# A change to a kernel

A Trainium2 kernel in Tile. Each change is traced through the code before it is run; then its result is given, and at the end why.

## The inputs

From the reference program:

~~~python
D_MODEL = 1024
BATCH = 1
SEQ = 1024
DEPTH = 1
D_FF = 2816
SSM_WIDTH = 512
SSM_GROUP = 16
SSM_GROUPS = SSM_WIDTH // SSM_GROUP
SSM_STATE = 64
DT_MIN = 1e-3
DT_MAX = 1e-1
ATT_HEADS = 8
ATT_HEAD_DIM = 64
ATT_WIDTH = ATT_HEADS * ATT_HEAD_DIM
GRID_W = 64
WIN_H = 8
WIN_W = 16
IN_COLS = SSM_WIDTH + 3 * ATT_WIDTH + 2 * D_MODEL
SPLITS = (SSM_WIDTH,
          SSM_WIDTH + ATT_WIDTH,
          SSM_WIDTH + 2 * ATT_WIDTH,
          SSM_WIDTH + 3 * ATT_WIDTH,
          SSM_WIDTH + 3 * ATT_WIDTH + D_MODEL)
EPS = 1e-6
NEG_INF = -1e30
kernel_name = "hybrid_s5_natten_macaron_encoder"
~~~

The reference program's inputs, by name, type and shape:

~~~text
x: float32 [1, 1024, 1024]
ffn1_norm: float32 [1, 1024]
ffn1_w_gate: float32 [1, 1024, 2816]
ffn1_w_up: float32 [1, 1024, 2816]
ffn1_w_down: float32 [1, 2816, 1024]
mix_norm: float32 [1, 1024]
w_in: float32 [1, 1024, 4096]
ssm_a_re_fwd: float32 [1, 32, 64]
ssm_a_im_fwd: float32 [1, 32, 64]
ssm_log_dt_fwd: float32 [1, 32]
ssm_b_re_fwd: float32 [1, 32, 64, 16]
ssm_b_im_fwd: float32 [1, 32, 64, 16]
ssm_c_re_fwd: float32 [1, 32, 16, 64]
ssm_c_im_fwd: float32 [1, 32, 16, 64]
ssm_a_re_bwd: float32 [1, 32, 64]
ssm_a_im_bwd: float32 [1, 32, 64]
ssm_log_dt_bwd: float32 [1, 32]
ssm_b_re_bwd: float32 [1, 32, 64, 16]
ssm_b_im_bwd: float32 [1, 32, 64, 16]
ssm_c_re_bwd: float32 [1, 32, 16, 64]
ssm_c_im_bwd: float32 [1, 32, 16, 64]
ssm_d: float32 [1, 512]
ssm_w_glu: float32 [1, 512, 512]
ssm_b_glu: float32 [1, 512]
att_rpb: float32 [1, 8, 15, 31]
w_branch_ssm: float32 [1, 512, 1024]
w_branch_att: float32 [1, 512, 1024]
w_out: float32 [1, 1024, 1024]
ffn2_norm: float32 [1, 1024]
ffn2_w_gate: float32 [1, 1024, 2816]
ffn2_w_up: float32 [1, 1024, 2816]
ffn2_w_down: float32 [1, 2816, 1024]
final_norm: float32 [1024]
~~~

## The kernel

This version passes the check below. Parts that the changes do not touch are left out, as marked.

~~~python
import itertools
import math
import concourse.bass as bass
import concourse.tile as tile
from concourse import mybir
F32 = mybir.dt.float32
F32R = mybir.dt.float32r
I32 = mybir.dt.int32
AF = mybir.ActivationFunctionType
ALU = mybir.AluOpType
PSUM = bass.MemoryType.PSUM
DRAM = bass.MemoryType.DRAM
P = 128
KD = 8
NT = 1024
HALF = 512
NF = 22
EPS = 1e-6
BIG = 1e30
G1, GM, G2, GF, DS, BG = 0, 8, 16, 24, 32, 36
NVEC = 40
# ... lines 22 to 29 left out
def hs(half):
    return slice(half * HALF, half * HALF + HALF)
RAWS, PARTS = 4, 8
FILLED, ACT, TAIL = 7, 26, 3
NP = NF // 2
FIRST = (1, 2, 6, 7, 5, 4, 3)
THEN = (1, 6, 2, 7, 5, 4, 3)
class Weights:
    def __init__(self, nc, pool):
        self.nc, self.pool = nc, pool
        self.raws, self.loaded, self.live = [], 0, 0
        self.units, self.split, self.at = [], 0, 0
        self.tiles, self.parts, self.pairs, self.jobs = {}, {}, {}, {}
    def plan(self, src):
        self.units.append(("u", len(self.raws)))
        self.raws.append(src)
    def plan_half(self, src):
        self.units.append(("h", len(self.raws)))
        self.raws.append(src)
    def plan_pairs(self, pairs, order, later=None):
        for p, q in order:
            if p not in self.pairs:
# ... lines 52 to 77 stand in the diff
            n = src.shape[1]
            raw = self.pool.tile([P, 1024], F32, tag="wr", name="wr", bufs=RAWS)
            self.nc.sync.dma_start(out=raw[:, :n], in_=src)
            self.tiles[self.loaded] = raw
            self.loaded += 1
            self.live += 1
    def drop(self, i):
        del self.tiles[i]
        self.live -= 1
    def blocks(self, p):
        st = self.pairs[p]
        if "S" in st:
            return
# ... lines 91 to 98 stand in the diff
            i = u[1]
            self.load(i + 1)
            raw = self.tiles[i]
            n = self.raws[i].shape[1]
            hi, lo = (self.pool.tile([P, 1024], F32R, tag="wp", name="wp", bufs=PARTS) for _ in (0, 1))
            cuts = [0, P, n] if self.split < 2 else [0, n]
            for a, b in zip(cuts, cuts[1:]):
                nc.scalar.copy(hi[:, a:b], raw[:, a:b])
                nc.vector.tensor_tensor(
                    out=lo[:, a:b], in0=raw[:, a:b], in1=hi[:, a:b].bitcast(F32), op=ALU.subtract
                )
            self.parts[self.split] = (hi, lo)
            self.drop(i)
        else:
            if u[0] == "h":
                i = u[1]
                self.load(i + 1)
                src = self.tiles[i][:, :HALF]
            else:
# ... lines 118 to 120 left out
                src = st["S"][q]
            t = self.pool.tile([P, 1024], F32R, tag="wp", name="wp", bufs=PARTS)
            hi, lo = t[:, :HALF], t[:, HALF:]
            nc.scalar.copy(hi, src)
            nc.vector.tensor_tensor(out=lo, in0=src, in1=hi.bitcast(F32), op=ALU.subtract)
            self.parts[self.split] = (hi, lo)
            if u[0] == "h":
                self.drop(i)
            else:
                for i, left in st["left"].items():
                    if q in left:
                        left.remove(q)
                        if not left:
                            self.drop(st["raw"] + i)
        if self.split in self.jobs:
            self.job(*self.jobs.pop(self.split))
        self.split += 1
        self.load(len(self.raws))
        if u[0] == "p":
            for v in self.units[self.split : self.split + 3]:
                if v[0] == "p" and self.loaded >= self.pairs[v[1]]["raw"] + 2:
                    self.blocks(v[1])
    def cost(self, i):
        return 2 if self.units[i][0] == "u" else 1
    def prepare(self, upto):
        while self.split < min(upto, len(self.units)):
            self.prepare_one()
    def fill(self, parts):
        while self.split < len(self.units):
            if sum(self.cost(i) for i in range(self.at - 1, self.split + 1)) > parts:
                break
            self.prepare_one()
    def next(self, ahead=2):
        if ahead is not None:
            self.prepare(self.at + 1 + ahead)
        got = self.parts.pop(self.at)
        self.at += 1
        return got
class Body:
# ... lines 160 to 163 left out
    def bank(self, name="ps"):
# ... lines 165 to 168 left out
    def square_add(self, st, h, eng=None, sl=WHOLE):
        nc, n = self.nc, h.shape[1]
        if "acc" not in st:
            st["acc"] = self.const.tile([P, HALF], F32, tag="acc", name="acc", bufs=2)
            nc.scalar.activation(out=st["acc"][:, sl], in_=h, func=AF.Square)
        else:
            sq = self.const.tile([P, HALF], F32, tag="sq", name="sq", bufs=2)
            nc.scalar.activation(out=sq[:, :n], in_=h, func=AF.Square)
            acc = st["acc"][:, sl]
# ... lines 178 to 186 left out
    def rstd(self, st, half, then=None, n=HALF, keep=True, at=0):
        nc = self.nc
        ps, m = self.bank(), n // P
        for t in range(m):
            self.mm(ps[:, 2 * t : 2 * t + 2], st["acc"][:, at + t * P : at + t * P + P], self.ones[:, 0:2])
        new = lambda x: self.const.tile([P, 8], F32, tag=x, name=x, bufs=2)
        y = self.rt[half] = new("rt")
# ... lines 194 to 200 left out
        def spread():
            ps = self.bank()
            self.mm(ps[:, :n], self.ones, diag[:, :n])
            if keep:
                self.rs[half] = self.const.tile([P, HALF], F32, tag="rs", name="rs", bufs=2)
                nc.scalar.copy(self.rs[half][:, :n], ps[:, :n])
            if then:
                then(self.rs[half] if keep else ps)
        self.defer(1, spread)
    def enter(self, h, k, half, gcol, u, pool, tag):
# ... lines 211 to 214 left out
        g = self.vecs[:, gcol + k : gcol + k + 1]
        nc.scalar.activation(out=hi, in_=h[k][half], func=AF.Copy, scale=g)
        nc.vector.scalar_tensor_tensor(
            out=lo, in0=h[k][half], scalar=g, in1=hi.bitcast(F32), op0=ALU.mult, op1=ALU.subtract
        )
        u[0][k][half], u[1][k][half] = hi, lo
    def new_u(self):
        return [[None, None] for _ in range(KD)], [[None, None] for _ in range(KD)]
    def defer(self, n, fn):
        self.later.append([n, fn])
    def poke(self):
        for item in list(self.later):
            item[0] -= 1
            if item[0] <= 0:
                self.later.remove(item)
                item[1]()
    def split(self, hi, lo, x):
        self.nc.scalar.copy(hi, x)
        self.nc.vector.tensor_tensor(out=lo, in0=x, in1=hi.bitcast(F32), op=ALU.subtract)
    def normed(self, h, gcol, u, place):
# ... lines 235 to 238 left out
        def done(d, half):
            if order[half]:
                parts(order[half][-1], half)
            order[half].append(d)
            self.square_add(sts[half], h[d][half], nc.vector)
            if len(order[half]) == KD:
# ... lines 245 to 247 left out
    def passes(self, banks, w, cols, xh, xl, ks, halves=(0, 1), first=True, last=True):
        wh, wl = w
        n = len(ks)
        for part, xs in ((wh, (xh, xl)), (wl, (xh,))):
            for i, k in enumerate(ks):
                for j, x in enumerate(xs):
                    for half in halves:
                        st = first and part is wh and i == 0 and j == 0
                        sp = last and part is wl and i == n - 1
                        self.mm(banks[half], part[:, cols(i)], x[k][half], st, sp)
                        yield
    def run(self, gen):
        for _ in gen:
            pass
    def plan_ffn(self, W, name, wg, wu, wd, plain):
        for f in range(plain):
            W.plan(wg[f])
            W.plan(wu[f])
        fs = range(plain, NF)
        order = [((name, f), q) for q in FIRST for f in fs[:2]] + [((name, f), q) for f in fs[2:] for q in THEN]
# ... lines 268 to 274 stand in the diff
        assert len(later) == NP
        W.plan_pairs({(name, f): (wu[f], wg[f]) for f in fs}, order, later)
        src = {
            1: lambda p: wd[2 * p][:, :HALF], 2: lambda p: wd[2 * p + 1][:, :HALF], 4: lambda p: wd[2 * p + 1][:, HALF:],
            5: lambda p: sums[0, p], 6: lambda p: sums[1, p], 7: lambda p: sums[2, p], 3: lambda p: sums[3, p],
        }
        for q in THEN:
            for p in range(NP):
                W.plan_half(src[q](p))
    def scale(self, x, k, half, gcol, rs):
        t = x[k][half]
        self.nc.vector.scalar_tensor_tensor(
            out=t, in0=t, scalar=self.vecs[:, gcol + k : gcol + k + 1], in1=rs, op0=ALU.mult, op1=ALU.mult
        )
    def combine(self, x, gcol=None):
        nc, T = self.nc, {}
# ... lines 291 to 296 stand in the diff
            T.setdefault(q, ([], []))
            pool, tag, n = (self.big, "b", None) if j < big else (self.tmp, "act", ACT)
            hi, lo = (pool.tile([P, HALF], F32R, tag=tag, name="tq", bufs=n) for _ in (0, 1))
            self.split(hi, lo, src[j])
            T[q][0].append(hi)
            T[q][1].append(lo)
        def parts(q, src, big):
            for j in range(4):
                part(q, j, src, big)
        def ahead():
            for j in range(4):
# ... lines 308 to 314 stand in the diff
            nc.scalar.activation(out=gh, in_=b12[j], func=AF.Copy, scale=g(j))
            nc.vector.scalar_tensor_tensor(out=d, in0=b22[j], scalar=g(j + 4), in1=gh, op0=ALU.mult, op1=ALU.subtract)
            b12[j] = gh
            f[3].append(d)
        def ahead_scaled(rs):
# ... lines 320 to 326 stand in the diff
            for j in range(4):
                self.scale(x, j + 4, 1, gcol, rs)
        def diff(o, u, v):
            for j in range(4):
                m(o[j], u[j], v[j], ALU.subtract)
        return {
            "B11": lambda: parts(1, b11, 0),
            "B21": lambda: parts(2, b21, 4),
            "ahead": ahead,
            "pre": pre,
# ... lines 337 to 366 stand in the diff
        wg, wu = W.next(1), W.next(1)
        got = []
        for half in (0, 1):
            g, u = {half: self.bank()}, {half: self.bank()}
            for k in range(KD):
                for banks, w in ((g, wg), (u, wu)):
                    self.run(self.passes(banks, w, lambda i: col(k), uh, ul, [k], (half,), k == 0, k == KD - 1))
                after(half * KD + k)
            got.append((f, g[half], u[half], half))
        return got
    def evac_plain(self, f, gate, up, half):
        nc = self.nc
        sg, a = (self.tmp.tile([P, HALF], F32, tag="act", name=n, bufs=ACT) for n in ("sg", "a"))
        nc.vector.tensor_tensor(out=sg, in0=gate, in1=self.rs[half], op=ALU.mult)
        nc.scalar.activation(out=sg, in_=sg, func=AF.Silu)
        nc.vector.tensor_tensor(out=a, in0=up, in1=self.rs[half], op=ALU.mult)
        nc.vector.tensor_tensor(out=a, in0=a, in1=sg, op=ALU.mult)
        if half == 0:
            self.half0 = a
        else:
            self.activated(f, self.half0, a, sg)
    def gate_up(self, plain, after):
        nc, W = self.nc, self.W
        fs = range(plain, NF)
        order = [(f, q) for q in FIRST for f in fs[:2]] + [(f, q) for f in fs[2:] for q in THEN]
        st = {f: {} for f in fs}
        bank_of = {1: "a", 2: "a", 6: "b", 7: "b", 4: "b", 5: "c", 3: "c"}
        add = lambda o, u, v: nc.vector.tensor_tensor(out=o, in0=u, in1=v, op=ALU.add)
        new = lambda n: self.tmp.tile([P, HALF], F32, tag="act", name=n, bufs=ACT)
        for n, (f, q) in enumerate(order):
# ... lines 397 to 399 left out
            if first:
                s[bank_of[q]] = self.bank()
# ... lines 402 to 414 left out
            elif q == 6:
                s["u"] = new("u")
                add(s["u"], s["t"], ps)
            elif q == 7:
                s["v"] = new("v")
# ... lines 420 to 429 stand in the diff
                nc.vector.tensor_tensor(out=s["t"], in0=s["t"], in1=s["a"], op=ALU.mult)
                self.activated(f, s["t"], s["u"], s["v"])
# ... lines 432 to 444 stand in the diff
            if n == last - 1:
                self.down_split(0)
        self.early = ({}, {})
        self.gate_up(plain, after)
    def down_load(self, n):
# ... lines 450 to 453 left out
    def down_split(self, n):
        raw, parts = self.early
        if n < 7 * NP and n not in parts:
            hi, lo = (self.tmp.tile([P, HALF], F32R, tag="act", name="ap", bufs=ACT) for _ in (0, 1))
            self.split(hi, lo, raw.pop(n))
            parts[n] = (hi, lo)
# ... lines 460 to 473 stand in the diff
            o = bank[:, sl]
            self.mm(o, wh[:, c], xh[:, sl], first, False, go_on)
# ... lines 476 to 488 stand in the diff
            key = {1: 0, 2: 0, 6: 1, 7: 1, 4: 1, 5: 0, 3: 0}[q]
            if first:
                banks[key] = [self.bank() for _ in range(4)]
            mine = banks[key]
            for p in range(NP - TAIL * (q == 3)):
                for n in range(at + 1, at + 5):
                    self.down_load(n)
                w = W.next(3)
                x = parts.pop(at)
                for i in range(4):
# ... lines 499 to 514 stand in the diff
            self.down_load(n)
        for n in last:
            self.down_split(n)
        ended = []
        for j, sl in enumerate(spans):
            for i in range(4):
                for n in last:
                    product(units[n - at], parts[n], i, mine[i], sl, False, n == last[-1], True)
# ... lines 523 to 531 stand in the diff
        nc.sync.dma_start(out=raw, in_=self.a["ssm_p"])
        are, aim, ldt = raw[:, 0, :], raw[:, 1, :], raw[:, 2, :]
        count = [0]
        def new():
            count[0] += 1
            return pool.tile([P, NG], F32, tag="sp", name=f"sp{count[0]}", bufs=14)
# ... lines 538 to 541 left out
        def ts(x, s1, op0, s2=None, op1=None, out=None):
            out = new() if out is None else out
            if op1 is None:
                nc.vector.tensor_scalar(out=out, in0=x, scalar1=s1, scalar2=None, op0=op0)
            else:
                nc.vector.tensor_scalar(out=out, in0=x, scalar1=s1, scalar2=s2, op0=op0, op1=op1)
# ... lines 548 to 553 left out
        def nearest(x, scale):
            n = ts(x, scale, ALU.mult, MAGIC, ALU.add)
            return ts(n, MAGIC, ALU.subtract, out=n)
# ... lines 557 to 572 left out
        def sincos(x):
# ... lines 574 to 595 left out
            tt(eb, ec, ALU.subtract, out=eb)
            tt(q, q, ALU.mult, out=q)
            ts(q, 4.0, ALU.is_equal, out=q)
            tt(ea, q, ALU.subtract, out=ea)
# ... lines 600 to 604 left out
            tt(c, s, ALU.subtract, out=c)
# ... lines 606 to 629 left out
        tt(mag, cs, ALU.mult, out=L[:, 0, 1, :])
        tt(mag, sn, ALU.mult, out=L[:, 1, 1, :])
# ... lines 632 to 637 left out
        tt(den, t, ALU.add, out=den)
# ... lines 639 to 642 left out
        tt(u, v, ALU.add, out=u)
        tt(u, t, ALU.mult, out=self.f[:, 0, :])
        tt(ni, are, ALU.mult, out=u)
        tt(nr, aim, ALU.mult, out=v)
        tt(u, v, ALU.subtract, out=u)
        tt(u, t, ALU.mult, out=self.f[:, 1, :])
        yield
        self.rho = keep.tile([P, NG], F32, name="rho")
        tt(mag, mag, ALU.mult, out=mag)
        tt(mag, mag, ALU.mult, out=mag)
        tt(mag, mag, ALU.mult, out=self.rho)
# ... lines 654 to 669 left out
    def ssm_k0(self, q):
# ... lines 671 to 692 left out
        src = bass.AP(tensor=self.k0s.tensor, offset=self.k0s.offset + q * P * P, ap=[[16 * P + 16, 8], [P, 16], [1, 16]])
# ... lines 694 to 710 left out
    def ssm_prep(self, b):
        nc, pool, st = self.nc, self.ssm, {}
# ... lines 713 to 737 left out
        ):
            t = pool.tile([P, 2, 8, 16], F32, tag=tag, name=tag, bufs=1)
            for g in (0, 1):
                pwg = lambda c: w[:, c, :, 2 * b + g].unsqueeze(2).to_broadcast([P, 8, 16])
                row = lambda x: x[:, g, :].unsqueeze(1).to_broadcast([P, 8, 16])
# ... lines 743 to 745 left out
        st.update(pad=pad, le=le, lo=lo)
        self.ss[b] = st
    def ssm_table(self, b):
        nc, pool, st = self.nc, self.ssm, self.ss[b]
# ... lines 750 to 767 left out
        nc, pool, st = self.nc, self.ssm, self.ss[b]
# ... lines 769 to 791 left out
    def ssm_loads(self, b):
        nc, pool, st = self.nc, self.ssm, self.ss[b]
# ... lines 794 to 796 left out
        for g in (0, 1):
            src = bass.AP(
# ... lines 799 to 802 left out
        nc, pool, st = self.nc, self.ssm, self.ss[b]
# ... lines 804 to 822 left out
    def ssm_scan(self, b):
        nc, pool, st = self.nc, self.ssm, self.ss[b]
# ... lines 825 to 844 left out
        s2, x2 = f(s), f(ta)
# ... lines 846 to 849 left out
        nc, pool, st = self.nc, self.ssm, self.ss.pop(b)
# ... lines 851 to 914 left out
    def ssm_inputs(self, u, pool, side):
# ... lines 916 to 918 left out
        waiting = []
        def leave(c, banks):
            z = pool.tile([P, NT], F32, tag="z", name="z", bufs=2)
            zv = z.rearrange("p (s r c) -> p c s r", s=8, r=16)
            for half in (0, 1):
                src, rs = view(banks[half]), view(self.rs[half])
                nc.vector.tensor_tensor(
                    out=zv[:, 4 * half : 4 * half + 4], in0=src[:, :, ::-1], in1=rs[:, :, ::-1], op=ALU.mult
                )
            for b in range(4):
                for g in (0, 1):
                    o = 32 * b + 16 * g
                    nc.sync.dma_start(
                        out=self.zs[4 * c + b].rearrange("(s c) g j -> g c s j", s=8)[g],
                        in_=z[o : o + 16].rearrange("p (s j) -> p s j", s=8),
                    )
        for c in range(4):
            w = W.next()
            banks = {}
            for halves in ((0,), (1,)) if c == 0 else ((0, 1),):
                banks.update({half: self.bank() for half in halves})
                ks = [*range(4, KD), *range(4)]
                self.run(self.passes(banks, w, lambda i: col(ks[i]), *u, ks, halves))
                self.poke()
            waiting.append((c, banks))
            if c:
                while self.later:
                    self.poke()
                while waiting:
                    leave(*waiting.pop(0))
            side()
    def gates(self, u):
        nc, W = self.nc, self.W
        for c in range(16):
            w = W.next()
            banks = [self.bank(), self.bank()]
# ... lines 955 to 959 left out
    def values(self, u, V):
        nc, W = self.nc, self.W
        for half in (0, 1):
            banks = [self.bank() for _ in range(4)]
# ... lines 964 to 979 left out
    def heads(self, u):
        nc, W = self.nc, self.W
        box = {}
        def queries_keys(hp, own, stage):
            got = []
            for which in (0, 1):
                w = W.next()
                banks = [self.bank(), self.bank()]
# ... lines 988 to 997 left out
                scale = 1.0 if which else -0.125
                for half in (0, 1):
                    t = stage.tile([P, HALF], F32, tag="st", name="qt", bufs=4)
# ... lines 1001 to 1008 left out
    def attend(self, V, queries_keys, box, y, s, at):
# ... lines 1010 to 1081 left out
        items = [(hp, c) for hp in range(4) for c in range(8)]
        jobs = [(y, self.sd, i, half, 0.5) for i in range(4) for half in (0, 1)]
# ... lines 1084 to 1086 left out
        held, ending = [], iter(())
# ... lines 1088 to 1120 left out
    def bias(self, h):
        nc, pool = self.nc, self.pre
        raw = pool.tile([P, 384], F32, tag="raw", name="raw", bufs=1)
        src = self.a["rpb"][h]
# ... lines 1125 to 1171 left out
    def glu(self, y, held):
        nc, W = self.nc, self.W
        for d in range(4):
            w = W.next()
            banks = [self.bank(), self.bank()]
# ... lines 1177 to 1183 left out
        for d, half, _ in held:
# ... lines 1185 to 1200 left out
        for i, (d, half, g) in enumerate(held):
# ... lines 1202 to 1208 left out
        t = pool.tile([P, HALF], F32, tag="st", name="ft", bufs=4)
        self.nc.sync.dma_start(out=t, in_=job[1][job[2], :, hs(job[3])])
        return job, t
    def fetched(self, got):
        (out, _, i, half, scale), t = got
# ... lines 1214 to 1216 left out
        nc.vector.scalar_tensor_tensor(
            out=lo, in0=t, scalar=scale, in1=hi.bitcast(F32), op0=ALU.mult, op1=ALU.subtract
        )
        out[0][i][half], out[1][i][half] = hi, lo
    def merge_ahead(self, a):
        W = self.W
        ahead, ba = self.ahead = [W.next(), W.next(1)], {}
        for d in (0, 1):
            banks = [self.bank(), self.bank()]
            col = lambda i: slice((4 + i) * P, (5 + i) * P)
            yield from self.passes(banks, ahead[d], col, *a, range(3), (0, 1), True, False)
            for half in (0, 1):
                ba[d, half] = banks[half]
    def merge(self, s, a):
        nc, W = self.nc, self.W
        mh, ml, g, bs, ended = [], [], {}, {}, []
        def load():
            if loads:
                d, half = loads.pop(0)
                ready.append((d, half))
                for i in (0, 1):
                    t = self.tmp.tile([P, HALF], F32, tag="act", name="gl", bufs=ACT) if d else self.big.tile(
                        [P, HALF], F32, tag="b", name="gl"
                    )
                    g[d, i, half] = t
                    nc.sync.dma_start(out=t, in_=self.gs[8 * i + d, :, hs(half)])
        def scaled(u):
            for i in (0, 1):
                t = g[u[0], i, u[1]]
                nc.vector.tensor_tensor(out=t, in0=t, in1=self.rs[u[1]], op=ALU.mult)
# ... lines 1247 to 1250 left out
        def product(x, w, o, half, ks=range(4), ps=None):
            banks = {half: ps or self.bank()}
            col = lambda i: slice((o + ks[i]) * P, (o + ks[i]) * P + P)
            self.run(self.passes(banks, w, col, *x, ks, (half,), 0 in ks, 3 in ks))
            return banks[half]
        loads = [(d, half) for d in range(KD) for half in (0, 1)]
        ready = []
        for _ in range(5):
            load()
        for _ in range(4):
            scaled(ready[0])
            sigmoid(ready.pop(0))
# ... lines 1263 to 1266 left out
        W.prepare(W.at + 2)
        for d in range(KD):
            w = ahead.pop(0) if ahead else W.next()
            pool, tag, n = (self.big, "b", None) if d < 4 else (self.tmp, "act", ACT)
            hi, lo = ([pool.tile([P, HALF], F32R, tag=tag, name="m", bufs=n) for _ in (0, 1)] for _ in (0, 1))
            for half in (0, 1):
                x, y = g.pop((d, 0, half)), g.pop((d, 1, half))
                ps = bs.pop((d, half)) if d < 2 else product(s, w, 0, half)
                nc.vector.tensor_tensor(out=x, in0=x, in1=ps, op=ALU.mult)
                ps = product(a, w, 4, half, (3,), ba.pop((d, half))) if d < 2 else product(a, w, 4, half)
                nc.vector.tensor_tensor(out=y, in0=y, in1=ps, op=ALU.mult)
                nc.gpsimd.tensor_tensor(out=x, in0=x, in1=y, op=ALU.add)
                while ended:
                    self.split(*ended.pop(0))
                ended.append((hi[half], lo[half], x))
                if d and ready:
                    scaled(ready[0])
                    sigmoid(ready.pop(0))
                if d and (d, half) > (1, 0):
                    load()
            mh.append(hi)
            ml.append(lo)
        self.split(*ended.pop(0))
        return mh, ml
    def project(self, m, h, done):
        nc, W = self.nc, self.W
        for half in (0, 1):
            for d in range(KD):
                w = W.next()
                ps = {half: self.bank()}
                self.run(self.passes(ps, w, lambda i: slice(i * P, i * P + P), *m, range(KD), (half,)))
                self.poke()
                nc.vector.tensor_tensor(out=h[d][half], in0=h[d][half], in1=ps[half], op=ALU.add)
                done(d, half)
    def build(self):
        nc, tc, a = self.nc, self.tc, self.a
        pool = lambda name, bufs=1, **kw: tc.tile_pool(name=name, bufs=bufs, **kw)
        with pool("const") as const, pool("w", 3) as wp, pool("big", 48) as big, pool("dram", space=DRAM) as dram, pool(
# ... lines 1305 to 1311 stand in the diff
            self.ys = scratch("ys", [4 * P, NT])
            self.rows = scratch("rows", [NG, 16, RL])
            self.k0s = scratch("k0s", [4, P, P])
            self.gs = scratch("gs", [16, P, NT])
            self.ya = scratch("ya", [4, P, NT])
            self.sd = scratch("sd", [4, P, NT])
            self.hd = scratch("hd", [KD, P, NT])
            self.tq = scratch("tq", [7, NP, P, HALF])
            self.sums = {i: scratch(f"sums{i}", [4, NP, P, HALF]) for i in (1, 2)}
            self.hm = scratch("hm", [KD, P, NT])
# ... lines 1322 to 1324 left out
            h = [self.pair(F32, "h") for _ in range(KD)]
            self.vecs = const.tile([P, NVEC], F32, name="vecs")
            nc.sync.dma_start(out=self.vecs, in_=a["vecs"])
            for k in range(KD):
                nc.sync.dma_start(out=h[k][0], in_=a["x"][k][:, hs(0)])
                if k < 2:
                    W.load(k + 1)
            for k in range(KD):
                nc.sync.dma_start(out=h[k][1], in_=a["x"][k][:, hs(1)])
# ... lines 1334 to 1340 left out
            with pool("ffn1", 2) as self.tmp:
                W.spool = self.tmp
                u = self.new_u()
                sts, sq = [{}, {}], ([], [])
                def square(k, half):
                    t = self.tmp.tile([P, HALF], F32, tag="act", name="sq", bufs=ACT)
                    nc.scalar.activation(out=t, in_=h[k][half], func=AF.Square)
                    sq[half].append(t)
# ... lines 1349 to 1352 left out
                for k in range(KD):
                    self.enter(h, k, 0, G1, u, big, "b")
# ... lines 1355 to 1358 left out
                for k in range(KD):
                    self.enter(h, k, 1, G1, u, big, "b")
                for k in range(KD):
                    square(k, 1)
                W.prepare(4)
                def after0(n):
                    if n == KD + 2:
                        self.rstd(sts[0], 0)
                def after1(n):
# ... lines 1368 to 1371 left out
                    if n == KD:
                        W.prepare(6)
                        self.evac_plain(*held.pop(0))
                        self.evac_plain(*held.pop(0))
                def after2(n):
                    if n == 4:
                        self.evac_plain(*held.pop(0))
                        self.evac_plain(*held.pop(0))
                    if n in more:
# ... lines 1381 to 1398 stand in the diff
                    mix_done(d, half)
                    nc.sync.dma_start(out=self.hd[d][:, hs(half)], in_=h2[d][half])
                self.feed_down(h2, a["x"], done1, [WHOLE])
            with pool("keep") as keep:
                with pool("sp") as sp:
# ... lines 1404 to 1406 left out
                with pool("ssm") as self.ssm:
                    self.ss = {}
                    g = self.ssm_steps()
                    V = []
                    rest = itertools.chain(self.gates(um), self.values(um, V))
                    for n, _ in enumerate(rest):
# ... lines 1413 to 1415 left out
            yp, s, at = (([[None, None] for _ in range(4)], [[None, None] for _ in range(4)]) for _ in (0, 1, 2))
            with pool("pre") as self.pre:
# ... lines 1418 to 1420 left out
                with pool("glu") as self.tmp:
# ... lines 1422 to 1426 left out
                    rest = itertools.chain(rest, queries_keys(0, True, self.tmp))
                    for n, _ in enumerate(rest):
# ... lines 1429 to 1431 left out
                with pool("mix") as self.mix:
                    self.attend(V, queries_keys, box, yp, s, at)
            with pool("ffn2", 2) as self.tmp:
                W.spool = self.tmp
                m = self.merge(s, at)
                x = [self.pair(F32, "h2") for _ in range(KD)]
                for half in (0, 1):
                    for k in range(KD):
                        nc.sync.dma_start(out=x[k][half], in_=self.hd[k][:, hs(half)])
                sums = [{}, {}]
                steps = self.combine(x, G2)
                def entered(d, half):
                    self.square_add(sums[half], x[d][half], nc.vector)
                    nc.sync.dma_start(out=self.hm[d][:, hs(half)], in_=x[d][half])
                    if half and d > 3:
                        steps["pre"](d - 4)
                    if d == KD - 1:
                        self.defer(2, lambda: self.rstd(sums[half], half, (first, second)[half], HALF, False))
                def first(rs):
                    for k in range(KD):
                        self.scale(x, k, 0, G2, rs)
                    steps["B11"]()
                    steps["B21"]()
                def second(rs):
                    steps["ahead scaled"](rs)
                self.project(m, x, entered)
                del m
                self.feed(steps, 0)
                h = [self.pair(F32, "h3") for _ in range(KD)]
                spans = [(0, WHOLE), (1, slice(0, 256)), (1, slice(256, HALF))]
                sts, ended = [{}, {}], [0, 0, 0]
                last = len(spans) - 1
# ... lines 1464 to 1470 stand in the diff
                                out=t, in0=t, scalar=self.vecs[:, GF + k : GF + k + 1], in1=rs[:, :n],
# ... lines 1472 to 1481 stand in the diff
                    self.square_add(sts[half], t, nc.vector, sl)
                    for i in range(len(spans)) if at is None else (at,):
                        if spans[i][0] == half:
                            ended[i] += 1
                            if i < last:
                                tt = h[d][half][:, spans[i][1]]
                                nc.scalar.activation(out=tt, in_=tt, func=AF.Copy, scale=self.vecs[:, GF + d : GF + d + 1])
                    if at is not None and ended[at] == KD:
                        then = lambda rs: finish(at, rs)
                        self.defer(
                            2, lambda: self.rstd(sts[half], half, then, sl.stop - sl.start, at < last, sl.start)
                        )
                self.feed_down(h, self.hm, done2, [sl for _, sl in spans[1:]])
                while self.later:
                    self.poke()
def layout(inputs):
    import numpy as np
    f = {k: np.asarray(v) for k, v in inputs.items()}
    c = np.ascontiguousarray
    def tiles(w, n=P):
# ... lines 1502 to 1505 left out
    a["x"] = c(x.reshape(KD, P, NT))
    for i in (1, 2):
        a[f"wg{i}"] = tiles(f[f"ffn{i}_w_gate"][0])
        a[f"wu{i}"] = tiles(f[f"ffn{i}_w_up"][0])
        a[f"wd{i}"] = c(f[f"ffn{i}_w_down"][0].reshape(NF, P, 1024))
    w_in = f["w_in"][0]
    a["w_in"] = tiles(w_in)
    a["w_v"] = c(w_in[:, 1536:2048].reshape(4, 2, P, 512).transpose(0, 2, 1, 3).reshape(4, P, 1024))
    a["w_glu"] = tiles(f["ssm_w_glu"][0])
    a["w_br"] = c(np.concatenate([tiles(f["w_branch_ssm"][0]), tiles(f["w_branch_att"][0])], axis=2))
    a["w_out"] = tiles(f["w_out"][0])
    col = lambda v: v.reshape(-1, P).T
    a["vecs"] = c(
# ... lines 1519 to 1537 left out
    row = (kr >= start) & (kr < start + 8)
    near = row & (kc - qc >= -8) & (kc - qc <= 7)
    a["mask"] = c(np.stack([np.where(v, 0.0, BIG) for v in (near, row)], axis=1).astype(np.float32))
    a["ident"] = np.eye(P, dtype=np.float32)
    return a
def program(nc, arrays):
    a = {
        n: nc.dram_tensor(f"in_{n}", v.shape, mybir.dt.from_np(v.dtype), kind="ExternalInput").ap()
        for n, v in arrays.items()
    }
    out = nc.dram_tensor("out", (KD, P, NT), F32, kind="ExternalOutput").ap()
    with tile.TileContext(nc) as tc:
        Body(nc, tc, a, out).build()
def kernel(**inputs):
# ... lines 1552 to 1557 left out
    r = run_bass_kernel_spmd(nc, [{f"in_{n}": v for n, v in arrays.items()}], core_ids=[0])
    y = np.asarray(r.results[0]["out"]).reshape(1024, 64, 16).transpose(2, 1, 0).reshape(1, 1024, 1024)
    return np.ascontiguousarray(y)
~~~

## The check

Each version is built for the chip and then run in the instruction-level simulator with its race detector on. The run must end, and the outputs must be finite and agree with the reference within bounds. A version can fail by a data race, a semaphore race, a deadlock, NaN or inf, wrong values, a read of memory that it has not written, or a refusal by the build. The simulator fills memory that was never written with NaN and refuses most reads of bytes that still belong to an earlier tile. Tile gives a tile its slot at its first write; tiles of one tag take their slots in the order in which the code first writes them, while other ready work may be reordered; a deadlock over slots is found when the kernel is built. The race detector takes semaphore waits and drains, with what follows from them, as order. Queue order serves between TensorE's matmuls and transposes, except in the row-tile case below; on another engine it does not order a compute instruction's write after an earlier compute instruction's read, whatever the distance. It also counts as data races, when nothing orders them, two engines on one PSUM bank and 32-partition quadrant, reads included; two matmuls from different row tiles of one tiling mode into one bank and quadrant; and two Pool instructions in which different Q7 cores both read or both write the same 16 partitions, the cores being counted from each operand's start partition. A wait on an engine's compute instruction covers its earlier compute instructions. Most reads of SBUF or PSUM bytes last written under another tensor's name are refused, padding included.

## Change 1, to the kernel above

~~~diff
--- before.py
+++ after.py
@@ -52,26 +52,18 @@
                 self.pairs[p] = {"raw": len(self.raws)}
                 self.raws.extend(pairs[p])
                 if p in later:
-                    cols, to = later[p]
-                    self.jobs[len(self.units) + 2] = (len(self.raws), to)
-                    self.raws.extend(cols)
+                    self.jobs[len(self.units) + 2] = later[p]
             self.units.append(("p", p, q))
-    def combinations(self, a11, a12, a21, a22):
-        s1, s2, s4 = (self.spool.tile([P, HALF], F32, tag="ws4", name="ws", bufs=6) for _ in range(3))
-        m = lambda o, u, v, op: self.nc.gpsimd.tensor_tensor(out=o, in0=u, in1=v, op=op)
-        m(s1, a21, a22, ALU.add)
-        m(s2, s1, a11, ALU.subtract)
-        m(a21, a11, a21, ALU.subtract)
-        m(s4, a12, s2, ALU.subtract)
-        return {1: a11, 6: s2, 2: a12, 7: a21, 5: s1, 4: a22, 3: s4}
-    def job(self, i, to):
-        self.load(i + 2)
-        x, y = self.tiles[i], self.tiles[i + 1]
-        got = self.combinations(x[:, :HALF], y[:, :HALF], x[:, HALF:], y[:, HALF:])
-        for q, dst in to.items():
-            self.nc.sync.dma_start(out=dst, in_=got[q])
-        self.drop(i)
-        self.drop(i + 1)
+    def add(self, out, x):
+        self.nc.gpsimd.dma_start(out=out, in_=x, accum_op=ALU.add)
+    def job(self, a, to):
+        a11, a12, a21, a22 = a
+        for q, x in ((5, a21), (7, a11), (6, a22), (3, a12)):
+            self.nc.sync.dma_start(out=to[q], in_=x)
+        self.add(to[5], a22)
+        self.add(to[7], a21)
+        self.add(to[6], to[7])
+        self.add(to[3], to[6])
     def load(self, upto):
         while self.loaded < min(upto, len(self.raws)) and self.live < RAWS:
             src = self.raws[self.loaded]
@@ -91,8 +83,16 @@
         i = st["raw"]
         self.load(i + 2)
         x, y = self.tiles[i], self.tiles[i + 1]
-        st["S"] = self.combinations(x[:, :HALF], x[:, HALF:], y[:, :HALF], y[:, HALF:])
-        st["left"] = {0: {1, 2}, 1: {4, 7}}
+        s3, s2, s4 = (self.spool.tile([P, HALF], F32, tag="ws4", name="ws", bufs=6) for _ in range(3))
+        a, b = self.raws[i], self.raws[i + 1]
+        for t, src in ((s3, a[:, :HALF]), (s2, b[:, HALF:]), (s4, a[:, HALF:])):
+            self.nc.sync.dma_start(out=t, in_=src)
+        self.add(s3, b[:, :HALF])
+        self.add(s2, s3)
+        self.add(y[:, :HALF], b[:, HALF:])
+        self.add(s4, s2)
+        st["S"] = {1: x[:, :HALF], 6: s2, 2: x[:, HALF:], 7: s3, 5: y[:, :HALF], 4: y[:, HALF:], 3: s4}
+        st["left"] = {0: {1, 2}, 1: {4, 5}}
     def prepare_one(self):
         nc, u = self.nc, self.units[self.split]
         if u[0] == "u":
@@ -268,7 +268,7 @@
         sums = self.sums[name]
         later = {
             (name, plain + 2 + p * (NF - plain - 3) // NP): (
-                (wd[2 * p], wd[2 * p + 1]), {q: sums[i, p] for i, q in enumerate((5, 6, 7, 3))}
+                tuple(wd[2 * p + j][:, hs(i)] for i in (0, 1) for j in (0, 1)), {q: sums[i, p] for i, q in enumerate((5, 6, 7, 3))}
             )
             for p in range(NP)
         }
@@ -291,6 +291,9 @@
         self.T = T
         m = lambda o, u, v, op: nc.vector.tensor_tensor(out=o, in0=u, in1=v, op=op)
         b11, b12, b21, b22 = ([x[4 * i + j][n] for j in range(4)] for i, n in ((0, 0), (0, 1), (1, 0), (1, 1)))
+        less = lambda o, u, v: nc.vector.scalar_tensor_tensor(
+            out=o, in0=u, scalar=-1.0, in1=v, op0=ALU.mult, op1=ALU.subtract
+        )
         f = {2: [], 3: []}
         small = lambda: self.tmp.tile([P, HALF], F32, tag="act", name="tf", bufs=ACT)
         def part(q, j, src, big):
@@ -308,7 +311,7 @@
                 f[3].append(small())
                 f[2].append(small())
                 m(f[3][j], b22[j], b12[j], ALU.subtract)
-                m(f[2][j], f[3][j], b11[j], ALU.add)
+                less(f[2][j], f[3][j], b11[j])
         g = lambda k: self.vecs[:, gcol + k : gcol + k + 1]
         def pre(j):
             gh, d = (self.big.tile([P, HALF], F32, tag="b", name="tf") for _ in (0, 1))
@@ -320,7 +323,7 @@
             for j in range(4):
                 f[2].append(small())
                 m(f[3][j], f[3][j], rs, ALU.mult)
-                m(f[2][j], f[3][j], b11[j], ALU.add)
+                less(f[2][j], f[3][j], b11[j])
                 part(6, j, f[2], 4)
             for j in range(4):
                 m(b12[j], b12[j], rs, ALU.mult)
@@ -337,30 +340,35 @@
             "ahead scaled": ahead_scaled,
             "T2": lambda: parts(6, f[2], 4),
             "T3": lambda: parts(7, f[3], 4),
-            "t1": lambda: diff(b12, b12, b11),
+            "t1": lambda: diff(b12, b11, b12),
             "T1": lambda: parts(5, b12, 4),
-            "t4": lambda: diff(f[2], b21, f[2]),
+            "t4": lambda: [less(f[2][j], f[2][j], b21[j]) for j in range(4)],
             "T4": lambda: parts(4, f[2], 4),
             "B22": lambda: parts(3, b22, 2),
         }
     def activated(self, f, t, u, v):
-        m = lambda o, x, y, op: self.nc.vector.tensor_tensor(out=o, in0=x, in1=y, op=op)
         to = lambda q, x: self.nc.sync.dma_start(out=self.tq[q - 1, f // 2], in_=x)
+        def sum_to(q, o, x, y, sign=1.0):
+            def go():
+                self.nc.vector.scalar_tensor_tensor(
+                    out=o, in0=x, scalar=sign, in1=y, op0=ALU.mult, op1=ALU.subtract
+                ) if sign < 0 else self.nc.vector.tensor_tensor(out=o, in0=x, in1=y, op=ALU.subtract)
+                to(q, o)
+            self.todo.append(go)
         if f % 2 == 0:
             to(1, t)
-            m(v, u, t, ALU.subtract)
-            to(5, v)
+            sum_to(5, v, t, u)
             self.held = (t, u)
         else:
             t0, u0 = self.held
             to(2, t)
             to(3, u)
-            m(v, u, u0, ALU.subtract)
-            to(7, v)
-            m(u0, v, t0, ALU.add)
-            to(6, u0)
-            m(t0, t, u0, ALU.subtract)
-            to(4, t0)
+            sum_to(7, v, u, u0)
+            sum_to(6, u0, v, t0, -1.0)
+            sum_to(4, t0, u0, t, -1.0)
+    def work(self, n=1):
+        for _ in range(min(n, len(self.todo))):
+            self.todo.pop(0)()
     def gate_up_plain(self, f, uh, ul, after):
         W = self.W
         col = lambda i: slice(i * P, i * P + P)
@@ -420,10 +428,10 @@
                 add(s["v"], s["t"], ps)
             elif q == 5:
                 add(s["v"], s["v"], ps)
-                nc.scalar.activation(out=s["v"], in_=s["v"], func=AF.Silu)
+                nc.scalar.activation(out=s["v"], in_=s["v"], func=AF.Silu, scale=-1.0)
             elif q == 4:
                 add(s["t"], s["t"], ps)
-                nc.scalar.activation(out=s["t"], in_=s["t"], func=AF.Silu)
+                nc.scalar.activation(out=s["t"], in_=s["t"], func=AF.Silu, scale=-1.0)
             elif q == 3:
                 add(s["u"], s["u"], ps)
                 nc.vector.tensor_tensor(out=s["u"], in0=s["u"], in1=s["v"], op=ALU.mult)
@@ -432,13 +440,17 @@
                 st[f] = None
             W.fill(FILLED)
             after(n)
-    def feed(self, steps, plain):
-        rest = {2: ("T3", "t1"), 5: ("T1", "t4"), 7: ("T4",), 9: ("B22",)}
+            if n > 12:
+                self.work()
+    def feed(self, steps, plain, others={}):
+        rest = {2: ("T3",), 4: ("t1",), 5: ("T1", "t4"), 7: ("T4",), 9: ("B22",)}
         last = 7 * (NF - plain) - 1
         def after(n):
             self.poke()
             for x in rest.get(n, ()):
                 steps[x]()
+            if n in others:
+                others[n]()
             if n == last - 5:
                 for i in range(2):
                     self.down_load(i)
@@ -460,14 +472,16 @@
     def feed_down(self, h, src, done, spans):
         nc, W = self.nc, self.W
         parts = self.early[1]
-        for half in (1, 0):
-            for k in range(KD):
+        loads = [(k, half) for ks, half in ((range(4), 1), (range(4, KD), 0), (range(4, KD), 1), (range(4), 0)) for k in ks]
+        def load():
+            if loads:
+                k, half = loads.pop(0)
                 nc.sync.dma_start(out=h[k][half], in_=src[k][:, hs(half)])
         blocks = {
             1: (((0, 1), (1, 0), (1, 1)), False), 6: (((0, 1),), False), 2: (((0, 0),), True),
             7: (((1, 1),), False), 5: (((1, 1),), True), 4: (((1, 0),), True),
         }
-        banks, todo = {}, []
+        banks, todo = {}, self.todo
         def product(w, x, i, bank, sl, first, last, go_on):
             (wh, wl), (xh, xl) = w, x
             c = slice(i * P, i * P + P)
@@ -476,13 +490,11 @@
             self.mm(o, wh[:, c], xl[:, sl], False, False, go_on)
             self.mm(o, wl[:, c], xh[:, sl], False, last, go_on)
         def add(i, row, half, bank, ends, sl=WHOLE):
-            t = h[4 * row + i][half][:, sl]
-            nc.vector.scalar_tensor_tensor(out=t, in0=bank[:, sl], scalar=0.5, in1=t, op0=ALU.mult, op1=ALU.add)
+            t, c = h[4 * row + i][half][:, sl], (0.5, -0.5)[row]
+            nc.vector.scalar_tensor_tensor(out=t, in0=bank[:, sl], scalar=c, in1=t, op0=ALU.mult, op1=ALU.add)
             if ends:
                 done(4 * row + i, half, sl)
-        def work(n):
-            for _ in range(min(n, len(todo))):
-                todo.pop(0)()
+        work = self.work
         at = 0
         for q in THEN:
             first = q in (1, 6, 5)
@@ -499,16 +511,16 @@
                     product(w, x, i, mine[i], WHOLE, first and p == 0, p == NP - 1, not first)
                 for n in (at + 1, at + 2):
                     self.down_split(n)
+                load()
                 work(2 if q == 6 or p < 2 else 1)
                 self.poke()
                 at += 1
             if q != 3:
-                work(len(todo))
+                work(NF)
                 into, ends = blocks[q]
                 for row, half in into:
                     for i in range(4):
                         todo.append(lambda i=i, row=row, half=half, mine=mine, ends=ends: add(i, row, half, mine[i], ends))
-        work(len(todo))
         last = range(at, at + TAIL)
         units = [W.next(1 if n == at + TAIL - 1 else 2) for n in last]
         for n in last:
@@ -523,9 +535,11 @@
                 while ended:
                     add(*ended.pop(0))
                 ended.append((i, 0, 1, mine[i], True, sl))
+                work()
                 self.poke()
         while ended:
             add(*ended.pop(0))
+        work(NF)
     def ssm_params(self, pool, keep):
         nc = self.nc
         raw = pool.tile([P, 3, NG], F32, name="sraw")
@@ -1305,7 +1319,7 @@
             "psum", 8, space=PSUM
         ) as psum, tc.manual_schedule():
             self.const, self.big, self.psum = const, big, psum
-            self.later, self.rs, self.rt = [], {}, {}
+            self.later, self.todo, self.rs, self.rt = [], [], {}, {}
             self.W = W = Weights(nc, wp)
             scratch = lambda name, shape: dram.tile(shape, F32, name=name)
             self.zs = scratch("zs", [NB, P, 2, P])
@@ -1381,18 +1395,22 @@
                         steps[more[n]]()
                 held = self.gate_up_plain(0, *u, after0)
                 add_up(1)
+                for half in (0, 1):
+                    for k in range(KD):
+                        nc.scalar.activation(
+                            out=h[k][half], in_=h[k][half], func=AF.Copy, scale=self.vecs[:, G1 + k : G1 + k + 1]
+                        )
                 held += self.gate_up_plain(1, *u, after1)
                 for half in (0, 1):
                     for k in range(KD):
-                        self.scale(h, k, half, G1, self.rs[half])
+                        t = h[k][half]
+                        nc.vector.tensor_tensor(out=t, in0=t, in1=self.rs[half], op=ALU.mult)
                 steps = self.combine(h)
                 more = {6: "B11", 8: "ahead", 12: "B21"}
                 held += self.gate_up_plain(2, *u, after2)
                 W.fill(FILLED)
                 steps["T2"]()
-                self.evac_plain(*held.pop(0))
-                self.evac_plain(*held.pop(0))
-                self.feed(steps, 3)
+                self.feed(steps, 3, {0: lambda: self.evac_plain(*held.pop(0)), 3: lambda: self.evac_plain(*held.pop(0))})
                 h2 = [self.pair(F32, "h") for _ in range(KD)]
                 mix_done = self.normed(h2, GM, um, ((big, "b"), (big, "b")))
                 def done1(d, half, sl):
@@ -1464,7 +1482,7 @@
                 def finish(at, rs):
                     half, sl = spans[at]
                     n = sl.stop - sl.start
-                    for k in range(KD):
+                    def leave(k):
                         t = h[k][half][:, sl]
                         if at == last:
                             nc.vector.scalar_tensor_tensor(
@@ -1472,10 +1490,15 @@
                                 op0=ALU.mult, op1=ALU.mult,
                             )
                         else:
-                            nc.gpsimd.tensor_tensor(out=t, in0=t, in1=rs[:, :n], op=ALU.mult)
+                            nc.vector.tensor_tensor(out=t, in0=t, in1=rs[:, :n], op=ALU.mult)
                         o = half * HALF
                         eng = nc.scalar if at == last and k % 2 else nc.sync
                         eng.dma_start(out=self.out[k][:, o + sl.start : o + sl.stop], in_=t)
+                    for k in range(KD):
+                        if at:
+                            leave(k)
+                        else:
+                            self.todo.append(lambda k=k: leave(k))
                 def done2(d, half, sl):
                     t = h[d][half][:, sl]
                     at = spans.index((half, sl)) if (half, sl) in spans else None
~~~

### Trace

1. Hunks in order.
- Weights.plan_pairs/job: wd sums no longer go through "wr" tiles and Pool; they are built in the DRAM `sums` scratch by copies and accumulating DMAs.
- Weights.blocks: three "ws4" tiles and `y[:, :HALF]` filled by DMA and accumulation; sums have new signs.
- plan_ffn: `later` holds four DRAM slices.
- combine: `less` gives -u-v; T1, T2, T4 change sign.
- activated: the sums go to `self.todo`; new `work`.
- gate_up: Silu with scale=-1; `work()` once n > 12. feed: `others`, t1 moved to 4.
- feed_down: loads of h one per unit; row 1 scaled by -0.5; shared todo.
- build: `todo` list; h scaled in two steps; f=2 evacuation moved into feed.
- finish: VectorE multiply, the first span deferred.

2. Signs. Is the algebra still right? The code has S1=a21+a22, S3=a11+a21, S2=S3+a22, S4=a12+S2. With T3=b22-b12, T2=-(T3+b11), T1=b11-b12, T4=-T2-b21: a11b11+S2T2+S1T1+S4b22 gives C12, checked by Winograd's form with row 1 of A negated. Then M1+S2T2+S3T3+a22T4 is -C21 and M1+S2T2+S3T3+S1T1 is -C22. Row 1 is therefore negative. In gate_up row 1 is wg (the second of `(wu[f], wg[f])`), and `scale=-1.0` in Silu restores it; in feed_down `(0.5, -0.5)[row]` does. Closed.

3. activated. Even f: v=t-u, which is T1. Odd f: v=u-u0, then u0=-v-t0, then t0=-u0-t. The operands are bound at the call by `sum_to(...)`, and `t0, u0` are local. Signs agree with step 2.

4. Weight sums. job: to5=a21+a22, to7=a11+a21, to6=a22+to7, to3=a12+to6, matching step 2. The slices iterate i outside and j inside, giving a11=wd[2p] first half and a12=wd[2p+1] first half, as the old call order did. The Trainium skill puts accumulating DMA on GpSimd only, and `add` uses `nc.gpsimd`. It also warns that an accumulate beside another access of the same bytes needs the earlier DMA's semaphore; the destinations are pool tiles, whose accesses Tile orders. In blocks, s3 reads `b[:, :HALF]` from the DRAM source, so the later `add(y[:, :HALF], ...)` does not spoil it. `left` {1,2} and {4,5} are the units that still read x and y. "ws4" has 6 slots at 3 per pair. Closed.

5. Are the tq entries written before down_load reads them? The last odd f pushes three items at the last n; `work()` there pops one, and `work(2 ...)` at q=1, p=0 pops the other two. The q=6 entries start at unit 11. Closed.

6. feed_down loads. One per unit gives 11 by the end of q=1 and 16 at q=6, p=4. The adds of q=1 start at q=6, two per unit. The (1,1) adds are the ninth onward, popped at p=4, when the (4..7, half 1) loads (9 to 12) are done. Closed.

7. finish. The deferred `leave` reads rs of span 0. "rs" has two tiles, and span 2 keeps none (`at < last`). The final `work(NF)` takes up to 22 items. Closed as far as printed.

8. Slots of "act" in ffn1 (ACT=26). What does deferring the sums keep alive? No `work` runs before gate_up's n=13: `self.work` is new here, and its only calls are in gate_up under `n > 12` and in feed_down.
- f=0 evacuated in after1 (n==KD): t0, u0, v0 remain, because sum 5 still needs all three. 3 tiles.
- f=1 evacuated in after2 (n==4): t1 (read by sum 4), u1 (read by sum 7), v1. 6 tiles.
- "B11" at 6: `parts(1, b11, 0)`, with big=0, so all 8 tiles are "act" and serve q=1 for every f. 14.
- "ahead" at 8: f[3] and f[2], 4 each by `small()`. 22. "B21" and T2 go to `big`.

9. First trips of feed, plain=3, fs[:2]=3,4. FIRST gives n=0,1: q1; 2,3: q2; 4,5: q6; 6,7: q7.
- n=0: t of f=3, needed in SBUF because q=6 adds it to a PSUM bank and VectorE may take one PSUM tensor input. Its creation line is left out; taken as `new("t")`. 23. Then others[0] adds sg and a (25), sg being freed: 24.
- n=1: t of f=4: 25.
- n=2: T3 reads f[3] and frees 4: 21.
- n=3: others[3] adds sg and a, both kept (v2, u2): 23.
- n=4, 5: `s["u"] = new("u")` twice: 25.
- n=6: `s["v"] = new("v")`: 26, full.
- n=7: `new("v")` for f=4 is the 27th.
Whether s["a"] is also an "act" tile is in lines left out; if so, the limit is met earlier, at n=5.

10. What could free a slot for the 27th? f[2] is released only after T4, which is called in after(7), behind this VectorE add. Its split ends in a VectorE subtract. The nine plain tiles are released only by todo items from n=13. B11 stays throughout. In written order the VectorE add waits on VectorE work queued behind it: a cycle.

11. Could reordering save it? T4 writes into `big`, so it might run ahead and free 4. Then 23 are live after n=7, and B22 at n=9 needs 4 more: again 27. Only sums written at n≥13 could release some, and those would also have to move ahead. The context is opened with `tc.manual_schedule()`, whose name points to the written order.

12. What did the old code hold there? f=0 and f=1 were finished in place and freed, and f=2 left t and u only: 8+4+2+6=20 at n=7, or 22 with SBUF a. The change adds exactly the 7 tiles that deferral keeps.

13. Remaining places. h scaled by g in place comes after enter and square in program order, and feed_down reloads the residual from `a["x"]`. ffn2 has plain=0, so no plain tiles are held there. No earlier fault appears.

14. Weighing: values, DMA order and operands hold. The slot count in ffn1 exceeds 26 before the first deferred sum is written. A cycle over "act" slots, found at the build, is the forecast; the doubt is the hidden tile lines and how far work may be moved.

Verdict before the run: it deadlocks (chance of passing: 27 in 100).

### Result

The version deadlocked.

~~~text
DeadlockException: Deadlock detected!
Tile v_993 (needed by I-994, InstTensorTensor from kernel.py::402) is waiting for a slot of tag 'act' of pool 'ffn1' (bufs=26); all of that tag's slots are held by a_505, a_511, a_631, a_637, a_814, a_884, sg_510, sg_636, sg_883, t_805, t_832, tf_687, tf_691, tf_695, tf_699, tq_656, tq_657, tq_660, tq_661, tq_664, tq_665, tq_668, tq_669, u_903, u_927, v_976.
Tile wr_1091 (needed by I-1092, InstDMACopy from kernel.py::72) is waiting for a slot of tag 'wr' (without tag= or offset=, a tile's tag is its name) of pool 'w' (bufs=4); all of that tag's slots are held by wr_766, wr_771, wr_908, wr_932.
If the tiles on a line above must be live at the same time, raise bufs= for their tag or give some of them another tag.
  line 1580, in kernel: program(nc, arrays)
  line 1572, in program: with tile.TileContext(nc) as tc:
~~~

## Trying a fix

Steps 8 to 10 found it: v_993 is the 27th "act" tile, at n=7. Among the 26 holders, the a and sg tiles 505 to 637, 814, 883 and 884 are the nine plain tiles awaiting items that `if n > 12:` withholds. The wr_1091 line is likely a consequence.

~~~diff
--- before.py
+++ after.py
@@ -441,5 +441,5 @@
             W.fill(FILLED)
             after(n)
-            if n > 12:
+            if n < 5 or n > 12:
                 self.work()
     def feed(self, steps, plain, others={}):
~~~

One item at each n from 0 to 4 writes the sums of f=0 and f=1, then sum 5 of f=2, freeing seven tiles. At n=7 the count is 20, below 26; T4 then frees four and B22 takes four, so it stays 20. In ffn2 the list should be empty at n < 5. Fewer tiles are live throughout, so space is no new risk; a value, DMA or race fault hidden by the build failure remains the doubt. Chance of passing: 71 in 100.

The patched version passed the check.

The run confirms that popping at n=0 to 4 clears the build and that no second fault was hidden; the patched version was not run on a chip. The patch shortens the delay of the first five sums, and of the next few behind them; the items and their order are unchanged. "Fewer tiles are live throughout" is false: once the failing version's queue had drained, and in ffn2, the count would be the same. The run gives no live counts.

## Why change 1 failed

What would free a slot is coded after the waiting write, and the build did not bring it forward. The message does not name `tc.manual_schedule()`, which keeps the written order. The earlier kernel was protected because it computed these sums at once, inside `activated`.

On a chip. The build stops while the instructions are being ordered, so no program exists and nothing reaches a chip.

The trace in hindsight. Steps 8 to 10 decided it, and step 12's seven extra tiles (27 against 20) also hold: the patched version pops exactly the five items that free them.

Step 9 rested on left-out lines for t and s["a"]. The message shows t_805 and t_832 in 'act', and no further a tile beyond the six of the plain blocks, so the "earlier, at n=5" branch did not occur. Step 11's doubt about moving T4 ahead is settled: the build found no way out. The signs and DMA order of steps 2 to 7 stand unchanged in the patched version, which passed.

To carry over. When work that reads pool tiles is moved into a queue, recount that tag's live tiles from the push to the pop that releases them, including tiles held by other steps, and compare each new first write with `bufs`.
